# A change to a kernel

A Trainium2 kernel in raw Bass. Each change is traced through the code before it is run; then its result is given, and at the end why.

## The inputs

From the reference program:

~~~python
D_MODEL = 2048
BATCH = 1
SEQ = 512
DEPTH = 2
GRID_W = 64
CTX_LEN = 256
D_MIX = D_MODEL
D_CONV = D_MIX // 4
D_ATTN = D_MIX // 2
D_POOL = D_MIX // 4
N_HEADS = 8
V_DIM = D_ATTN // N_HEADS
QK_DIM = V_DIM // 2
ATTN_SCALE = QK_DIM ** -0.5
Q_BLOCK = 128
CONV_W = 3
POOL_WINDOWS = (2, 4, 8, 16)
N_POOL_GROUPS = 4
POOL_GROUP = D_POOL // N_POOL_GROUPS
ROPE_THETA = 10000.0
LN_EPS = 1e-5
RMS_EPS = 1e-5
DEEPNORM_ALPHA = (2 * DEPTH) ** 0.25
DEEPNORM_BETA = (8 * DEPTH) ** -0.25
SPLIT_SIZES = (D_CONV, D_CONV, D_CONV, D_CONV, D_ATTN, D_ATTN, D_ATTN, D_ATTN, D_POOL, D_POOL)
SPLIT_POINTS = tuple(int(s) for s in np.cumsum(SPLIT_SIZES)[:-1])
D_IN = sum(SPLIT_SIZES)
ATT_K_OFF = 4 * D_CONV + D_ATTN
ATT_V_END = 4 * D_CONV + 3 * D_ATTN
DEPTH_2 = 1
D_MIX_2 = D_MODEL
HEAD_DIM = 64
D_ATTN_2 = D_MIX_2 // 2
D_CONV_2 = D_MIX_2 - D_ATTN_2
N_Q_HEADS = D_ATTN_2 // HEAD_DIM
N_KV_HEADS = 4
GQA_GROUP = N_Q_HEADS // N_KV_HEADS
D_KV = N_KV_HEADS * HEAD_DIM
def setup_inputs(seed=0):
    out = dict(first_inputs(seed))
    for name, value in second_inputs(seed + 1).items():
        if name != "x":
            out[name + "_2"] = value
    return out
def setup_inputs(seed=0):
    import zlib
    import numpy as np
    out = dict(_drawn_inputs(seed))
    spreads = {}
    factors = {'ctx': 4.619,
     'b_mod': 6.473,
     'lam_q1': 8.0,
     'lam_k1': 8.0,
     'lam_q2': 8.0,
     'lam_k2': 8.0,
     'subln_g': 52.34,
     'pool_scale': 58.128,
     'sinks_2': 21.111,
     'rel_bias_2': 3.016}
    for name, (base, spread) in spreads.items():
        noise = np.random.default_rng([zlib.crc32(name.encode()), seed]).standard_normal(out[name].shape)
        drawn = base * np.exp(spread * noise) if base else spread * noise
        out[name] = __import__('jax').numpy.asarray(drawn.astype(out[name].dtype))
    for name, factor in factors.items():
        out[name] = (out[name] * factor).astype(out[name].dtype)
    return out
~~~

## The kernel

This version passes the check below. Parts that the changes do not touch are left out, as marked.

~~~python
import math
from contextlib import ExitStack
import numpy as np
import concourse.bass as bass
from concourse import mybir
F32 = mybir.dt.float32
F32R = mybir.dt.float32r
BF16 = mybir.dt.bfloat16
ALU = mybir.AluOpType
ACT = mybir.ActivationFunctionType
AX_X = mybir.AxisListType.X
P = 128
D = 2048
KT = D // P
SEQ, CTX = 512, 256
# ... lines 16 to 18 left out
PAD = max(WINDOWS) // 2
# ... lines 20 to 24 left out
BLOCK = 128
NEG = -3.0e38
MC = 512
MOD_KT = 2
MOD_TILES = KT // MOD_KT
MOD_COLS = MC // P
# ... lines 31 to 57 left out
M0_SLOTS = 4
# ... lines 59 to 69 left out
MOD_PARTS = 2 * MOD_TILES
MOD_LAYER = (0, 0, 1, 1, 2)
FIRST_OUT = {"c": [*range(11), 12, 13, 14, 11, 15], "a": [*range(11), 12, 13, 14, 15, 11]}
class At:
    def __init__(self, c, k=0, i=0):
        if isinstance(i, int):
            c, k, i = c + k * i, 0, 0
        self.c, self.k, self.i = c, k, i
    def __add__(self, n):
        return At(self.c + n, self.k, self.i)
    def __sub__(self, n):
        return self + -n
    @property
    def odd(self):
        assert self.k % 2 == 0
        return self.c % 2
    @property
    def half(self):
        assert self.k % 2 == 0
        return At(self.c // 2, self.k // 2, self.i)
    def times(self, n):
        return At(self.c * n, self.k * n, self.i)
    @property
    def val(self):
        return self.i * self.k + self.c if self.k else self.c
def build(nc, A, out):
    with ExitStack() as ctx:
        def sb(name, cols, dt=F32, rows=P):
# ... lines 98 to 101 left out
        def sem(name, credit=0):
            s = ctx.enter_context(nc.semaphore(name))
            credits[id(s)] = credit
            return s
# ... lines 106 to 112 left out
        xy = sb("xy", KT * SEQ)
# ... lines 114 to 117 left out
        ev = [sb(f"ev{n}", SEQ) for n in range(4)]
        evt = sb("evt", SEQ)
        work = sb("work", 4608)
        qb = sb("qb", SEQ)
        kb = sb("kb", CTX + 384)
        with nc.sbuf_tensor("c_ctx_row", [P, D], F32) as c_ctx_row:
# ... lines 124 to 129 left out
        modc = sb("modc", 5 * 48)
        csil = sb("csil", 48)
        ident = sb("ident", P)
        ones = sb("ones", P)
        edge = sb("edge", 4 * 16)
        lam = sb("lam", 2 * 8)
        sink = sb("sink", 16)
        small = sb("small", 32)
        msum = sb("msum", 2 * MOD_PARTS)
# ... lines 139 to 141 left out
        S = psum("S", 2048)
# ... lines 143 to 147 left out
        bias_row = kb[0:16, CTX:CTX + 384]
        mslot = (mraw[:, 0:MOD_KT * MC], mraw[:, MOD_KT * MC:])
        csil0 = rope[:, 0:KT * 32]
        mod0_sums, mod0_cols = misc, pv
        x_quarters = tuple(t.rearrange("p (k t) -> p k t", t=SEQ) for t in (gates[:, 0:4 * SEQ], c_ctx_row[:, 0:4 * SEQ]))
# ... lines 153 to 165 left out
        TOKENS = (slice(0, SEQ // 2), slice(SEQ // 2, SEQ))
# ... lines 167 to 180 left out
        y_pool_d = dram("y_pool_d", (P, 4, SEQ))
        m0_landed = [sem(f"m0_landed{n}") for n in range(4)]
        m0_used = sem("m0_used")
        m0_row = sem("m0_row")
# ... lines 185 to 190 stand in the diff
        u_ctx_ready = sem("u_ctx_ready")
        u_evac = sem("u_evac")
        y_pre = sem("y_pre")
        y_pool_st = sem("y_pool_st")
        y_pool_ld = sem("y_pool_ld")
# ... lines 196 to 215 left out
        consts = sem("consts")
        rope_land = sem("rope_land")
        late_consts = sem("late_consts")
        setup_act = sem("setup_act")
        setup_dve = sem("setup_dve")
        setup_pe = sem("setup_pe")
# ... lines 222 to 291 left out
        def shown(s, n):
            n = (n if isinstance(n, At) else At(n)) + credits[id(s)]
            assert n.c > 0 or n.k, "a wait for nothing"
            return n.val
        def grant(eng, *sems):
            for s in sems:
                eng.sem_inc(s, credits[id(s)])
        def vec(name, c=0, n=1):
            a = VEC_AT[name]
            return vecs[:, bass.ds(c + a, n)]
# ... lines 302 to 318 left out
        UPPER = KT * CTX
# ... lines 320 to 323 left out
        def early_place(q):
            at = UPPER * (q % 2)
# ... lines 326 to 372 left out
        def _(sp):
            def load(j, src):
                sp.wait_ge(lo_done, shown(lo_done, (j - 1).times(2)))
                sp.dma_start(raw[:, j.odd * D:(j.odd + 1) * D], src).then_inc(raw_landed[j.odd], 16)
            def stream(phase, w, t0):
# ... lines 378 to 380 left out
                        load(j_at(phase, i, p), w[bass.ds(i * tiles + (t0 + p), 1)])
                if n_iter == 1:
                    body(0)
# ... lines 384 to 404 stand in the diff
                s = e % M0_SLOTS
                if e >= M0_SLOTS:
                    sp.wait_ge(m0_used, shown(m0_used, e - M0_SLOTS + 1))
                sp.dma_start(xy[:, s * D:(s + 1) * D], A["wm0"][e:e + 1]).then_inc(m0_landed[s], 16)
# ... lines 409 to 412 left out
            loop(sp, 1, N_CONV, cconv)
# ... lines 414 to 423 left out
            at = 0
# ... lines 425 to 429 left out
            for h, first, last, done, n in ((0, 0, 8, x_ready, x_at + 8), (0, 8, KT, pool_out, KT - POOL_FIRST),
# ... lines 431 to 434 left out
                sp.wait_ge(done, shown(done, n))
                if done is pool_out:
                    sp.wait_ge(x_ready, shown(x_ready, x_at + POOL_FIRST))
                sp.dma_start(out[:, first:last, TOKENS[h]], xy3[:, first:last, TOKENS[h]]).then_inc(out_st, 16)
            sp.wait_ge(out_st, shown(out_st, 6 * 16))
        @block.gpsimd
        def _(pool):
            def mods(phase, i, tiles=range(MOD_TILES), per=MOD_TILES):
                sets, col = MOD_OF[phase]
                first = (3 * D // MC * MOD_LAYER[sets[0]] + col // MOD_COLS - 2 * D // MC) * MOD_TILES
                for t in tiles:
                    m = At(CHUNK0[phase] * MOD_TILES + t, per, i)
                    pool.wait_ge(mod_used, shown(mod_used, m - 1))
                    pool.sem_inc(pool_step, 1)
                    pool.dma_start(mraw[:, m.odd * MOD_KT * MC:(m.odd + 1) * MOD_KT * MC],
                                   A["wm"][bass.ds(i * per + (first + t), 1)]).then_inc(mraw_landed[m.odd], 16)
            def store_bias(n):
                pool.dma_start(bias_d[2 * n * P * 384:2 * (n + 1) * P * 384].rearrange("(h q n) -> h q n", q=P, n=384),
                               bias_row[2 * n:2 * (n + 1), :].unsqueeze(1).broadcast_to([2, P, 384])).then_inc(bias_st, 16)
            def head_step(c):
                def load_v(i, waits=True):
                    l = PASS[c] - 1
                    if waits:
                        pool.wait_ge(pv_done, shown(pv_done, At(8 * PASS[c], 1, i)))
                        pool.sem_inc(pool_step, 1)
                    pool.dma_start(vtok[:, SEQ:SEQ + CTX], v_ctx[l][bass.ds(i, 1)]).then_inc(v_ld, 16)
                def step(i, attn=True, attn2=True):
                    if c == "c":
                        mods("chead", i, range(MOD_TILES // 4), MOD_TILES // 4)
                    else:
                        mods(c + "head", i, range(2))
                        if attn:
                            pool.wait_ge(qk_ready, shown(qk_ready, At(8 * PASS[c], 1, i)))
                            pool.sem_inc(pool_step, 1)
                        pool.dma_start(k_raw, k_ctx[PASS[c] - 1][bass.ds(i, 1)]).then_inc(k_ld, 16)
                        mods(c + "head", i, range(2, MOD_TILES))
                    if c == "c":
                        pool.wait_ge(qk_ready, shown(qk_ready, At(1, 1, i)))
                        pool.sem_inc(pool_step, 1)
                        pool.dma_start(k_ctx[0][bass.ds(i, 1)], kb[:, 0:CTX]).then_inc(k_st, 16)
                        pool.wait_ge(vt_evac, shown(vt_evac, At(1, 1, i)))
                        pool.sem_inc(pool_step, 1)
                        pool.dma_start(v_ctx[0][bass.ds(i, 1)], vtok[:, 0:CTX]).then_inc(v_st, 16)
                        return
                    if attn:
                        load_v(i - 1, waits=attn2)
# ... lines 481 to 487 stand in the diff
                    load_v(N_HEADS - 1)
                    for n in range(N_HEADS - 2, N_HEADS):
                        store_bias(n)
# ... lines 491 to 494 left out
            def pool_weights(l):
                pool.dma_start(work[:, POOLW:POOLW + 512], A["pool_w"][l]).then_inc(pool_w_land, 16)
            def residual(c, phase, x):
                T = TOK.get(c, SEQ)
                def body(i, begun=False):
                    for p in range(4):
# ... lines 501 to 507 left out
                        pool.sem_inc(pool_step, 1)
                        pool.dma_start((qb, kb)[p % 2][:, 0:T],
                                       x[:, bass.ds(i * 4 + p, 1), :]).then_inc(xin_land[p % 2], 16)
                        if phase == "cout":
                            k = i * 4 + p
                            if k < KT // 2:
                                pool.dma_start(early_x(k), A["xT"][:, k]).then_inc(early_x_land, 16)
                            else:
                                pool.dma_start(late_x(k), A["xT"][:, k]).then_inc(x_land, 16)
# ... lines 517 to 519 left out
                elif phase == "aout":
# ... lines 521 to 523 left out
                    loop(pool, 0, 4, body)
            def store(c, dst, count):
                pool.wait_ge(x_ready, shown(x_ready, count))
                pool.dma_start(dst, xy3 if c != "c" else xy[:, KT * CTX:].rearrange("p (k t) -> p k t", t=CTX))\
                    .then_inc(x_st, 16)
            grant(pool, rest_done)
            pool.dma_start(vecs[:], A["vecs"]).then_inc(vecs_land, 16)
            for dst, src in ((ident[:], A["ident"]), (ev[2][:], A["lam"].partition_broadcast(P)),
                             (sink[:], A["sinks"].partition_broadcast(P)),
                             (ev[3][0:32, 0:16], A["rel_bias"]), (ev[3][0:32, 16:400], A["onehot"]),
                             (bias_row[:], A["negmask"])):
                pool.dma_start(dst, src).then_inc(consts, 16)
            pool.dma_start(edge[:], A["edge"]).then_inc(late_consts, 16)
            def c_row(v):
                for h in range(2):
                    row = csil_d[v:v + 1, P // 2 * h:P // 2 * (h + 1), :].rearrange("o p k -> (o p k)")
                    pool.dma_start(c_rows[v][h], row.partition_broadcast(P)).then_inc(c_land, 16)
            pool.wait_ge(setup_dve, shown(setup_dve, 1))
# ... lines 542 to 550 left out
            pool.dma_start(rope, A["rope"]).then_inc(rope_land, 16)
# ... lines 552 to 571 left out
            pool.dma_start(work[:, 0:KT * CTX].rearrange("p (k t) -> p k t", t=CTX), c1_d).then_inc(x_land, 16)
            pool.wait_ge(bias_st, shown(bias_st, 16 * N_HEADS))
            residual("a", "aout", A["xT"])
            def kv1_store(i):
                pool.wait_ge(acc_free, shown(acc_free, a_at("kv1", i, 1) + 1))
                pool.sem_inc(pool_step, 1)
                pool.dma_start(k_ctx[1][bass.ds(i, 1)], kb[:, 0:CTX]).then_inc(k_st, 16)
                pool.wait_ge(vt_evac, shown(vt_evac, At(VT0["kv1"] + 1, 1, i)))
                pool.sem_inc(pool_step, 1)
# ... lines 581 to 602 left out
            def biases(i):
                pool.wait_ge(b_used, shown(b_used, At(0, 1, i)))
                pool.sem_inc(pool_step, 1)
                for e in range(2):
                    rows = bass.AP(bias_d.tensor, i * (2 * P * 384) + (e * P * 384 + BLOCK - 1), [[383, P], [1, 256]])
                    pool.dma_start(ev[1][:, 256 * e:256 * e + 256], rows).then_inc(b_ld, 16)
# ... lines 609 to 625 left out
        def _(act):
            def f(out, in_, func=ACT.Copy, **kw):
                return nc.scalar.activation(out, in_, func, **kw)
# ... lines 629 to 643 left out
            def modulate_pair(c, src, T, scale, bias, i, normed=None, to=whole):
                for s in range(2):
# ... lines 646 to 651 left out
                    f(inputs(c, h_hi, k), src(k), ACT.Identity, scale=scale(k), bias=bias(k)).then_inc(hhi_done, 1)
# ... lines 653 to 922 left out
            def inverse_deviation(c, to=t2):
# ... lines 924 to 926 left out
                f(to[:], t2[:], ACT.Exp, scale=-0.5).then_inc(ln_sd, 1)
            def squares_to_add(c, T, g, base=0):
                to = norm_buffers(c)[3]
                act.wait_ge(sq_added, shown(sq_added, At(D_AT[c], 4, g)))
                for n in range(4):
                    act.wait_ge(d_ready, shown(d_ready, At(D_AT[c] + n + 1, 4, g)))
                    f(to[n][:, 0:T], part(c, base + g * 4 + n, T), ACT.Square).then_inc(sq_ready, 1)
            def deviation(c, T, count):
# ... lines 935 to 939 left out
                f(var[:, 0:T], var[:, 0:T], ACT.Exp, scale=-0.5).then_inc(ln_sd, 1)
            def norm_affine(c, T, layer, first=0, last=KT):
                def body(i):
                    act.wait_ge(n_ready, shown(n_ready, At(LN_AT[c] + 1, 1, i)))
                    f(part(c, i, T), part(c, i, T), ACT.Identity, scale=vec(f"ln_g{layer}", i),
                      bias=vec(f"ln_b{layer}", i)).then_inc(x_ready, 1)
                loop(act, first, last, body)
# ... lines 947 to 978 stand in the diff
            mod0_row(2)
            hi(At(2))
            early_high(2)
            mod0_row(3)
            hi(At(3))
            mod0_row(4)
            early_high(3)
            mod0_row(5)
            hi(j_at("cconv", 0, 0))
            context_quarter(0)
            mod0_row(6)
            context_quarter(1)
            act.wait_ge(u_ctx_ready, shown(u_ctx_ready, 1))
            act.wait_ge(m0_used, shown(m0_used, M0_STEPS - M0_SLOTS + 1))
# ... lines 993 to 1000 left out
            for g in range(4):
                f(u_padded(True)[:, g, PAD:PAD + SEQ], S[:, SEQ * g:SEQ * (g + 1)]).then_inc(u_evac, 1)
# ... lines 1003 to 1066 left out
            def first_taps(c, done):
                act.wait_ge(conv_done, shown(conv_done, done + CONV0["glu"]))
                f(tile(xy, c + 8, SEQ), work[:, 0:SEQ], ACT.Identity, scale=vec("dw", c * TAPS), bias=vec("dw_b", c))
                f(t2[:], work[:, 1:1 + SEQ], scale=vec("dw", c * TAPS + 1)).then_inc(taps_begun, 1)
# ... lines 1071 to 1129 left out
            def attn2(i, proj=True, attn=True, silu=False, gate=True):
                for p in range(2):
# ... lines 1132 to 1154 left out
                    if attn and p == 1:
                        for e in range(2):
                            act.wait_ge(t2_done, shown(t2_done, At(e - 1, 2, i)))
                            f(s2[e][:, P:1024], S[:, 1024 * e + P:1024 * (e + 1)]).then_inc(t2_evac, 1)
# ... lines 1159 to 1174 left out
            def pw(i):
                for t in range(2):
                    j = j_at("pw", i, t)
                    hi(j + 1)
                    for s in range(2):
# ... lines 1180 to 1187 left out
                        f(ev[s][:], acc[a.odd][:, :], ACT.Identity,
                          bias=vec("b_pw", i * 4 + m)).then_inc(acc_free, 1)
                for s in range(4):
                    f(tile(h_hi, i * 4 + s, SEQ), tile(xy, i * 4 + s, SEQ)).then_inc(hhi_done, 1)
# ... lines 1192 to 1197 left out
            for k in (6, 7):
                act.wait_ge(old_ready, shown(old_ready, 8 * ST_NO["g"] + k + 1))
                act.wait_ge(ssq_added, shown(ssq_added, 16 * ST_NO["g"] + k + 3))
                f(ev[(k + 6) % 4][:], tile(xy, k, SEQ), ACT.Square).then_inc(ssq_ready, 1)
            def new_square(h, m):
# ... lines 1203 to 1205 left out
                f(ev[n % 4][:, TOKENS[h]], tile(xy, 14 + m, SEQ)[:, TOKENS[h]], ACT.Square).then_inc(ssq_ready, 1)
            def last_inverse(h):
# ... lines 1208 to 1212 left out
                f(last_dev[h], t2[:, TOKENS[h]], ACT.Exp, scale=-0.5).then_inc(ln_sd, 1)
            def last_affine(h, first, last):
                for k in range(first, last):
                    x = tile(xy, k, SEQ)[:, TOKENS[h]]
                    act.wait_ge(n_ready, shown(n_ready, LN_AT["g"] + KT * h + k + 1))
                    f(x, x, ACT.Identity, scale=vec("ln_g2", k), bias=vec("ln_b2", k)).then_inc(x_ready, 1)
# ... lines 1219 to 1227 left out
        def _(pe):
            mm = nc.tensor.matmul
# ... lines 1230 to 1246 left out
            UPPER_FIRST = [*range(KT // 2, KT), *range(KT // 2)]
            def weight_tile(j, a, T, h, first=False, beside=None, at=0, beside_n=3, ks=range(KT)):
                pe.wait_ge(acc_free, shown(acc_free, a - 1))
                product(acc[a.odd][:, 0:T], j, ks, split_before=h if first else None,
                        beside=beside, at=at, beside_n=beside_n).then_inc(tile_done, 1)
# ... lines 1252 to 1271 left out
                        pair_block(o, j_at("cconv", 0, 0), H_AT["c.h"], t, k)
            def early_block(q, t, n, of_x):
                j = At(q)
                if n == 0 and t % 2 == 0:
# ... lines 1276 to 1281 stand in the diff
                begins, ends = (q, n) == (0, 0), (q, n) == (3, 3)
                if not of_x:
                    begins = begins and t % 2 == 0
                mm(o, w_hi[:, w], h_hi[:, x], start=begins, stop=False, skip_group_check=not of_x)
                mm(o, w_hi[:, w], h_lo[:, x], start=False, stop=False, skip_group_check=not of_x)
                last = mm(o, w_lo[:, w], h_hi[:, x], start=False, stop=ends, skip_group_check=not of_x)
                if n == 3 and of_x == (q == 3) and t == 1:
                    last.then_inc(half_done, 1)
                if n == 3 and of_x == (q == 3) and t == 3:
                    last.then_inc(tile_done, 1)
                if ends and not of_x and t == 3:
                    last.then_inc(u_ctx_ready, 1)
            def first_pair(j, a, T, h, at=0, beside=None):
# ... lines 1295 to 1297 left out
                def block(t, k):
                    pair_block(o, j, h, t, k, at)
# ... lines 1300 to 1304 left out
                        if beside is not None:
                            beside()
                    if k >= lag:
                        block(1, k - lag)
# ... lines 1309 to 1328 stand in the diff
                pe.wait_ge(box_ready, shown(box_ready, n + 1))
                if n == 0:
                    pe.wait_ge(pool_w_land, shown(pool_w_land, 16))
# ... lines 1332 to 1336 left out
                mm(early_mix[:, 0:T], work[:, POOLW + P * g:POOLW + P * (g + 1)], early_d[:, 0:T],
# ... lines 1338 to 1360 left out
            def heads(c):
# ... lines 1362 to 1408 left out
                def mean_squares(i, osq):
                    pe.wait_ge(osq_done, shown(osq_done, At(h0, 1, i)))
                    mm(misc[:, 0:T], ones[:], osq[:, 0:T], start=True, stop=True).then_inc(ms_done, 1)
                def ctx_step(i, attn=True, norm=True):
                    for p in range(4):
                        early = isinstance(i, int) and i < 4 and p == 3
# ... lines 1415 to 1445 left out
                def step(i, proj=True, attn=True, norm=True, norm2=True):
# ... lines 1447 to 1461 left out
                    for p in range(4):
                        at, n = (phase, i) if proj else (c + "pool", 0)
# ... lines 1464 to 1502 left out
            def project_out(c, phase, last_head=None):
                T = TOK.get(c, SEQ)
                def first_tile():
                    j, a = j_at(phase, 0, 0), a_at(phase, 0, 0)
                    at, o = UPPER if c == "c" else 0, acc[a.odd][:, 0:T]
# ... lines 1508 to 1523 left out
                def body(i, beside=None, beside_n=3, last=False, tiles=range(4)):
                    for p in tiles:
                        weight_tile(j_at(phase, i, p), a_at(phase, i, p), T, H_AT[c + ".y"], p == 0,
                                    beside=beside if p == 0 else None, at=UPPER if c == "c" else 0, beside_n=beside_n,
                                    ks=UPPER_FIRST if c in "ca" and last and p == 3 else range(KT))
# ... lines 1529 to 1560 left out
            def last_deviation_sums(h):
                pe.wait_ge(dsum_ready, shown(dsum_ready, ST_NO["g"] + h + 1))
                mm(last_sums[h][0], ones[:], t1[:, TOKENS[h]], start=True, stop=True).then_inc(stat_done, 1)
                pe.wait_ge(ssum_ready, shown(ssum_ready, ST_NO["g"] + h + 1))
                mm(last_sums[h][1], ones[:], ssq[:, TOKENS[h]], start=True, stop=True).then_inc(stat_done, 1)
            def deviation_sums(c):
                pe.wait_ge(dsum_ready, shown(dsum_ready, ST_NO[c] + 1))
                mm(stats[0], ones[:], t1[:], start=True, stop=True).then_inc(stat_done, 1)
                pe.wait_ge(ssum_ready, shown(ssum_ready, ST_NO[c] + 1))
                mm(stats[1], ones[:], ssq, start=True, stop=True).then_inc(stat_done, 1)
            def mean(c, T):
                pe.wait_ge(rsum_ready, shown(rsum_ready, LN_NO[c] + 1))
                mm(pv[:, 0:T], ones[:], t1[:, 0:T], start=True, stop=True).then_inc(mean_done, 1)
            def added_squares_sum(c, T):
                _, squares, bank, _ = norm_buffers(c)
                pe.wait_ge(sqsum_ready, shown(sqsum_ready, SQ_AT[c] + 1))
                mm(bank[:, 0:T], ones[:], squares[:, 0:T], start=True, stop=True).then_inc(sq_used, 1)
            grant(pe, half_done, tile_done, s_ready, t_done, pv_done, vt_done, sq_used, pv2_done)
# ... lines 1579 to 1596 stand in the diff
                        early_block(*b)
                    at = to
            for b in early[at:]:
                early_block(*b)
            mod0_transposes(M0_GROUPS - 1)
# ... lines 1602 to 1718 left out
        def _(dve):
            tt, ts, stt = nc.vector.tensor_tensor, nc.vector.tensor_scalar, nc.vector.scalar_tensor_tensor
            phases_done = [0]
            def phase_done(name):
                dve.drain()
                dve.sem_inc(dve_phase, 1)
                assert DVE_PHASES[phases_done[0]] == name, name
                phases_done[0] += 1
            def lo(j, halves=(0, 1)):
                for h in halves:
                    dve.wait_ge(hi_done, shown(hi_done, j.times(2) + (h + 1)))
                    s = slice(j.odd * D + h * D // 2, j.odd * D + (h + 1) * D // 2)
                    tt(w_lo[:, s], raw[:, s], w_hi[:, s].bitcast(F32), ALU.subtract).then_inc(lo_done, 1)
# ... lines 1732 to 1757 left out
            def mod_tiles(phase, i, tiles):
                sets, _ = MOD_OF[phase]
                for t in tiles:
# ... lines 1761 to 1767 left out
                    def add(v, q, n, to):
                        at = MOD_PARTS * v + t * D // 2 // n + q
# ... lines 1770 to 2024 left out
            def early_pool(n):
                if n:
# ... lines 2027 to 2029 left out
                    to = u_padded(True)[:, g, PAD:PAD + SEQ] if is_x else part("c", 12 + g, CTX)
# ... lines 2031 to 2051 left out
            def box_means(box, d, T, g):
# ... lines 2053 to 2056 left out
                src, n, dst = 0, 1, 1
                while n < w:
# ... lines 2059 to 2061 left out
                    src, n, dst = dst, 2 * n, (2 if dst == 1 else 1)
# ... lines 2063 to 2097 left out
            def project_out(c, phase, alpha, which=None):
# ... lines 2099 to 2155 left out
                def last_tiles():
# ... lines 2157 to 2164 left out
                    def evacuated(h, m):
                        a, cols = a_at(phase, 3, 2 + m), TOKENS[h]
# ... lines 2167 to 2171 left out
                    def squares(h):
                        dve.drain()
                        dve.sem_inc(dsum_ready, 1)
# ... lines 2175 to 2177 left out
                        dve.sem_inc(ssum_ready, 1)
                    def variance(h):
                        cols = TOKENS[h]
# ... lines 2181 to 2183 left out
                        dve.sem_inc(last_rest_ready, 1)
# ... lines 2185 to 2211 left out
                    for k in range(DVE_LAST, KT):
                        x = part(c, k)[:, TOKENS[1]]
                        ts(x, x, vec("ln_g2", k), vec("ln_b2", k), ALU.mult, ALU.add).then_inc(dve_out, 1)
                if c == "c":
# ... lines 2216 to 2218 left out
                    dve.sem_inc(rsum_ready, 1)
                else:
# ... lines 2221 to 2226 left out
                    dve.sem_inc(rsum_ready, 1)
# ... lines 2228 to 2234 left out
                    dve.sem_inc(dsum_ready, 1)
# ... lines 2236 to 2239 left out
                    dve.sem_inc(ssum_ready, 1)
                phase_done(phase)
            def finish_stats(c):
# ... lines 2243 to 2248 left out
                stt(t2[:], stats[1], 1.0 / D, t2[:], ALU.mult, ALU.subtract).then_inc(dev_ready, 1)
# ... lines 2250 to 2285 left out
            nc.vector.memset(csil0, 0.0)
# ... lines 2287 to 2289 left out
            dve.wait_ge(setup_act, shown(setup_act, 1))
            stt(t2[:, 0:48], t1[:, 0:48], 1.0, vec("c0", 0, 48), ALU.add, ALU.mult)
            dve.drain()
            ts(csil[:], t2[:, 0:48], 0.5, None, ALU.mult)
            ts(csil0.rearrange("p (k n) -> p n k", n=32)[:, 0:2, :],
               t2[:, 0:2 * KT].rearrange("p (n k) -> p n k", n=2), 0.5, None, ALU.mult)
            dve.drain()
# ... lines 2297 to 2303 stand in the diff
                dve.drain()
                for w in range(2):
                    to = modc[:, 48 * w + 16 * what + 4 * Q:48 * w + 16 * what + 4 * (Q + 1)]
                    stt(to, part_sums.rearrange("p (s w) -> p w s", w=2)[:, w, :], float(what),
# ... lines 2308 to 2316 stand in the diff
                        last = stt(h_lo[:, to], x, mod(m, 1, k), h_hi[:, to].bitcast(F32), ALU.mult, ALU.subtract)
                    last.then_inc(e_lo, 1)
# ... lines 2319 to 2330 stand in the diff
                s = vec(f"subln{l}")
                ts(s, s, 1.0 - LAM_INIT[l], None, ALU.mult)
            dve.drain()
            for l in range(DEPTH):
                ts(lam[:, l:l + 1], lam[:, l:l + 1], -LAM_INIT[l], None, ALU.add)
# ... lines 2336 to 2348 stand in the diff
            lo(At(2))
            early_low(2)
            mod0_add(3)
            lo(At(3))
            mod0_add(4)
            early_low(3)
            mod0_add(5)
            lo(j_at("cconv", 0, 0))
            context_quarter(0)
            mod0_add(6)
# ... lines 2359 to 2368 left out
            for c, l in (("c", 0), ("a", 0), ("b", 1)):
# ... lines 2370 to 2413 left out
                if c == "b":
# ... lines 2415 to 2417 left out
                    dve.sem_inc(rest_ready, 1)
                    dve.wait_ge(stat_done, shown(stat_done, 2 * ST_NO["b"] + 2))
                    dve.wait_ge(mean_sq, shown(mean_sq, 1))
                    stt(t2[:], stats[1], 1.0 / D, t2[:], ALU.mult, ALU.subtract).then_inc(dev_ready, 1)
# ... lines 2422 to 2459 left out
            def glu(i, first=False):
                for ch in range(2):
# ... lines 2462 to 2466 left out
                    stt(work[:, TAPS - 1:TAPS - 1 + SEQ], evt[:], 1.0, ev[0][:], ALU.add, ALU.mult).then_inc(conv_done, 1)
# ... lines 2468 to 2488 left out
            def conv_silu(i):
                for s in range(2):
                    dve.wait_ge(th_done, shown(th_done, At(s - 1, 2, i)))
                    u = tile(xy, i * 2 + (6 + s), SEQ)
                    stt(u, ev[2 * s][:], 1.0, u, ALU.add, ALU.mult).then_inc(u2_ready, 1)
            def gate2(i):
                dve.wait_ge(acc_free, shown(acc_free, a_at("attn2", i, 1) + 1))
                stt(tile(xy, i, SEQ), evt[:], 1.0, ev[3][:], ALU.add, ALU.mult).then_inc(gate_used, 1)
            def attn2(i, proj=True, attn=True, silu=False, gate=True):
                B = ev[1][:, :].rearrange("p (e k) -> p e k", e=2)
                for p in range(2):
# ... lines 2500 to 2503 left out
                    if attn and p == 0:
                        dve.wait_ge(b_ld, shown(b_ld, At(0, 32, i)))
                        dve.wait_ge(pv2_done, shown(pv2_done, At(-1, 1, i)))
                        for e in range(2):
# ... lines 2508 to 2514 left out
                            if e == 1:
                                dve.sem_inc(b_used, 1)
# ... lines 2517 to 2571 left out
def rope_tables():
# ... lines 2573 to 2575 left out
    rows, cols = (t // 64).astype(np.float32), (t % 64).astype(np.float32)
# ... lines 2577 to 2581 left out
def edge_table():
    T = 64
    out = np.zeros((4, 16), np.float32)
    for g, w in enumerate(WINDOWS):
        for e in range(16):
            t = e if e < 8 else T - 16 + e
            lo, hi = max(t - w // 2, 0), min(t + w - w // 2, T)
# ... lines 2589 to 2601 left out
def kernel(x, c, ctx, c_ctx, w_mod, b_mod, w_in, conv_w, lam_q1, lam_k1, lam_q2, lam_k2, subln_g,
# ... lines 2603 to 2606 left out
    def cols(a):
        return np.asarray(a).reshape(-1, P).T
    def tiles(w):
        w = np.asarray(w)
        k, n = w.shape
        return w.reshape(k // P, P, n // P, P).transpose(2, 1, 0, 3).reshape(n // P, P, k)
    def tokens(a):
        return np.ascontiguousarray(np.asarray(a)[0].T.reshape(KT, P, -1).transpose(1, 0, 2))
    def by_group(t, pool=(0, 1)):
        order = [g + 4 * p for g in range(4) for p in (0, 2, 1, 3)]
# ... lines 2617 to 2622 stand in the diff
        w = np.asarray(w)
        w = w.reshape(KT, P, -1).transpose(2, 1, 0).reshape(-1, MOD_COLS, P, 2, D // 2)
        return w.transpose(0, 1, 3, 2, 4).reshape(-1, P, D // 2)
    heads2 = [4 * (2 * pair + e) + g for pair in range(2) for g in range(4) for e in range(2)]
    head_cols = np.concatenate([np.arange(64 * h, 64 * h + 64) for h in heads2])
    w2 = np.asarray(w_in_2)[0]
# ... lines 2629 to 2631 left out
    weave = lambda *a: np.stack(a, axis=1).reshape(-1, P, D)
    pw = tiles(np.asarray(w_pw_2)[0]).reshape(4, 2, P, D // 2).transpose(0, 2, 1, 3).reshape(4, P, D)
# ... lines 2634 to 2639 left out
    vec = {"b_mod0": cols(b_mod[0]), "b_mod1": cols(b_mod[1]), "b_mod2": cols(b_ada_2),
# ... lines 2641 to 2643 left out
           "ln_g0": cols(ln_g[0]), "ln_g1": cols(ln_g[1]), "ln_g2": cols(ln_g_2),
           "ln_b0": cols(ln_b[0]), "ln_b1": cols(ln_b[1]), "ln_b2": cols(ln_b_2),
           "dw": np.asarray(conv_w_2)[0].reshape(TAPS, 8, P).transpose(2, 1, 0).reshape(P, 8 * TAPS),
           "dw_b": cols(conv_b_2), "cln_g": cols(conv_ln_g_2), "cln_b": cols(conv_ln_b_2), "b_pw": cols(b_pw_2),
           "c0": cols(c), "c1": cols(c_ctx), "c2": cols(c_2)}
    onehot, bar = distance_tables()
    wo0 = tiles(w_out[0])
    wo0[-1] = np.roll(wo0[-1], D // 2, axis=1)
    arrays = {
        "w0": np.concatenate([by_group(tiles(w_in[0]), (1,)), wo0]),
# ... lines 2654 to 2660 stand in the diff
        "vecs": np.concatenate([vec[n] for n, _ in VECS], axis=1),
        "lam": np.stack([lams[2 * a + s][l] for l in range(DEPTH) for a in range(2) for s in range(2)]).reshape(512),
        "sinks": np.asarray(sinks_2)[0][heads2],
        "rel_bias": np.asarray(rel_bias_2)[:, heads2],
        "pool_w": np.asarray(pool_w).transpose(0, 2, 1, 3).reshape(DEPTH, P, 512),
        "ident": np.eye(P, dtype=np.float32), "rope": rope_tables(), "edge": edge_table(),
# ... lines 2667 to 2676 left out
~~~

## The check

Each version is built for the chip and then run in the instruction-level simulator with its race detector on. The run must end, and the outputs must be finite and agree with the reference within bounds. A version can fail by a data race, a semaphore race, a deadlock, NaN or inf, wrong values, a read of memory that it has not written, or a refusal by the build. The simulator fills memory that was never written with NaN and refuses most reads of bytes that still belong to an earlier tile.

## Change 1, to the kernel above

~~~diff
--- before.py
+++ after.py
@@ -185,6 +185,7 @@
         m0_cols = sem("m0_cols")
         m0_sum = sem("m0_sum")
         m0_mod = sem("m0_mod")
+        bias_made = sem("bias_made")
         x0_landed = [sem(f"x0_landed{n}") for n in range(2)]
         e_hi = sem("e_hi")
         e_lo = sem("e_lo")
@@ -384,21 +385,22 @@
                 else:
                     loop(sp, 0, n_iter, body)
             w0, w1, w2 = A["w0"], A["w1"], A["w2"]
-            def load_x(q):
+            def load_x(q, first=0, last=4):
                 if q >= 2:
                     sp.wait_ge(e_lo, shown(e_lo, 4 * (q - 1)))
-                sp.dma_start(x_quarters[q % 2], A["xT"][:, 4 * q:4 * (q + 1)]).then_inc(x0_landed[q % 2], 16)
-                sp.dma_start(work[:, 4 * q * CTX:4 * (q + 1) * CTX].rearrange("p (k t) -> p k t", t=CTX),
-                             A["ctxT"][:, 4 * q:4 * (q + 1)]).then_inc(x0_landed[q % 2], 16)
-            EARLY_LOADS = {0: 0, 7: 1, 12: 2, 17: 3}
-            EARLY_X = {4: 0, 8: 1, 13: 2, 18: 3}
+                ks = slice(4 * q + first, 4 * q + last)
+                sp.dma_start(x_quarters[q % 2][:, first:last], A["xT"][:, ks]).then_inc(x0_landed[q % 2], 16)
+                sp.dma_start(work[:, ks.start * CTX:ks.stop * CTX].rearrange("p (k t) -> p k t", t=CTX),
+                             A["ctxT"][:, ks]).then_inc(x0_landed[q % 2], 16)
+            EARLY_LOADS = {2: 0, 7: 1, 12: 2, 17: 3}
+            EARLY_X = {2: (0, 0, 2), 4: (0, 2, 4), 8: (1,), 13: (2,), 18: (3,)}
             FIRST_LOADS = {25: 0, 29: 1}
             for e in range(M0_STEPS):
                 if e in EARLY_LOADS:
                     q = EARLY_LOADS[e]
                     load(At(q), A["wp0"][q:q + 1])
                 if e in EARLY_X:
-                    load_x(EARLY_X[e])
+                    load_x(*EARLY_X[e])
                 if e in FIRST_LOADS:
                     p = FIRST_LOADS[e]
                     load(j_at("cconv", 0, p), w0[p:p + 1])
@@ -481,7 +483,7 @@
                 step(0, attn=False)
                 step(1, attn2=False)
                 if c == "a":
-                    pool.wait_ge(setup_dve, shown(setup_dve, 3))
+                    pool.wait_ge(bias_made, shown(bias_made, 1))
                     for i in range(2, N_HEADS):
                         step(i)
                         store_bias(i - 2)
@@ -947,32 +949,37 @@
             grant(act, acc_free, exp_done, at_evac, var_ready, vt_evac, t2_evac)
             act.wait_ge(vecs_land, shown(vecs_land, 16))
             f(t1[:, 0:48], vec("c0", 0, 48), ACT.Tanh, scale=0.5).then_inc(setup_act, 1)
-            act.wait_ge(setup_dve, shown(setup_dve, 2))
-            f(small[:, 4:8], small[:, 0:4], ACT.Exp).then_inc(setup_act, 1)
             def mod0_row(g):
                 act.wait_ge(m0_used, shown(m0_used, 4 * (g + 1)))
                 if g >= 2:
-                    act.wait_ge(m0_cols, shown(m0_cols, g - 1))
+                    act.wait_ge(m0_cols, shown(m0_cols, g))
                 f(ev[g % 2][:], mod0_sums[:, :]).then_inc(m0_row, 1)
-            def early_high(q):
-                act.wait_ge(m0_mod, shown(m0_mod, q + 1))
-                act.wait_ge(x0_landed[q % 2], shown(x0_landed[q % 2], 32 * (q // 2 + 1)))
+            def mod0_half_row(h):
+                act.wait_ge(m0_used, shown(m0_used, 2 * (h + 1)))
+                f(ev[0][:, MC // 2 * h:MC // 2 * (h + 1)], mod0_sums[:, MC // 2 * h:MC // 2 * (h + 1)]).then_inc(m0_row, 1)
+            def early_high(q, first=0, last=4):
+                act.wait_ge(m0_mod, shown(m0_mod, q + 2 if q else last // 2))
+                act.wait_ge(x0_landed[q % 2], shown(x0_landed[q % 2], 16 * last if q == 0 else (0, 32, 96, 64)[q]))
                 if q >= 2:
                     act.wait_ge(tile_done, shown(tile_done, q - 1))
                 x_place, ctx_place = early_place(q)
-                for n in range(4):
+                for n in range(first, last):
                     k = 4 * q + n
                     f(h_hi[:, x_place(n)], x_quarters[q % 2][:, n, :], scale=mod(0, 1, k)).then_inc(e_hi, 1)
                     f(h_hi[:, ctx_place(n)], ctx_tile(k), scale=mod(1, 1, k)).then_inc(e_hi, 1)
             def context_quarter(q):
-                act.wait_ge(m0_mod, shown(m0_mod, 5 + q))
+                act.wait_ge(m0_mod, shown(m0_mod, 6 + q))
                 if q == 0:
                     act.wait_ge(tile_done, shown(tile_done, 3))
                 for i in range(2 * q, 2 * q + 2):
                     modulate_pair("c.h", ctx_tile, CTX, *by_set(1), i)
+            mod0_half_row(0)
             hi(At(0))
-            mod0_row(0)
-            early_high(0)
+            early_high(0, 0, 2)
+            mod0_half_row(1)
+            early_high(0, 2, 4)
+            act.wait_ge(setup_dve, shown(setup_dve, 2))
+            f(small[:, 4:8], small[:, 0:4], ACT.Exp).then_inc(setup_act, 1)
             mod0_row(1)
             hi(At(1))
             early_high(1)
@@ -1276,6 +1283,8 @@
                     pe.wait_ge(lo_done, shown(lo_done, j.times(2) + (1 + t // 2)))
                 if t == 0:
                     pe.wait_ge(e_lo, shown(e_lo, 4 * q + n + 1))
+                if (q, t, n, of_x) == (0, 3, 0, True):
+                    pe.wait_ge(bias_made, shown(bias_made, 1))
                 w = slice(j.odd * D + (4 * t + n) * P, j.odd * D + (4 * t + n + 1) * P)
                 x = early_place(q)[0 if of_x else 1](n)
                 o = S[:, SEQ * t:SEQ * (t + 1)] if of_x else acc[t // 2][:, CTX * (t % 2):CTX * (t % 2 + 1)]
@@ -1309,20 +1318,30 @@
             def mod0_step(e, slot):
                 g, part_k = e // 4, e % 4
                 pe.wait_ge(m0_landed[slot], shown(m0_landed[slot], 16 * (e // M0_SLOTS + 1)))
-                if g >= 1 and part_k == 0:
-                    pe.wait_ge(m0_row, shown(m0_row, g))
+                if g == 0:
+                    h, part_k = e // 2, e % 2
+                    to = mod0_sums[:, MC // 2 * h:MC // 2 * (h + 1)]
+                    for q in range(8):
+                        k, rows = 8 * part_k + q, slice(32 * (q % 4), 32 * (q % 4 + 1))
+                        last = mm(to[rows, :], csil0[:, 32 * k:32 * (k + 1)],
+                                  xy[:, slot * D + MC // 2 * q:slot * D + MC // 2 * (q + 1)],
+                                  start=part_k == 0 and q < 4, stop=part_k == 1 and q >= 4)
+                    last.then_inc(m0_used, 1)
+                    return
+                if part_k == 0:
+                    pe.wait_ge(m0_row, shown(m0_row, g + 1))
                 to = mod0_sums
                 for q in range(4):
                     k = 4 * part_k + q
                     last = mm(to[32 * q:32 * (q + 1), :], csil0[:, 32 * k:32 * (k + 1)],
                               xy[:, slot * D + MC * q:slot * D + MC * (q + 1)], start=part_k == 0, stop=part_k == 3)
                 last.then_inc(m0_used, 1)
-            def mod0_transposes(g):
+            def mod0_transposes(g, cols=range(MOD_COLS)):
                 to, row = mod0_cols, ev[g % 2]
-                pe.wait_ge(m0_row, shown(m0_row, g + 1))
+                pe.wait_ge(m0_row, shown(m0_row, g + 2 if g else cols.stop // 2))
                 if g >= 1:
-                    pe.wait_ge(m0_sum, shown(m0_sum, g))
-                for s in range(MOD_COLS):
+                    pe.wait_ge(m0_sum, shown(m0_sum, g + 1))
+                for s in cols:
                     last = nc.tensor.transpose(to[:, P * s:P * (s + 1)], row[:, P * s:P * (s + 1)], ident[:])
                 last.then_inc(m0_cols, 1)
             def early_product(n):
@@ -1579,18 +1598,20 @@
             pe.wait_ge(setup_dve, shown(setup_dve, 1))
             early = [(q, t, n, of_x) for q in range(3) for t in range(4) for n in range(4) for of_x in (True, False)]
             early += [(3, t, n, of_x) for of_x in (False, True) for t in range(4) for n in range(4)]
-            FIRST_EARLY, KEPT = 4, 5
+            early[0:32] = [(0, t, n, of_x) for first in (0, 2) for t in range(4) for n in (first, first + 1) for of_x in (True, False)]
+            FIRST_EARLY, KEPT = 2, 5
             at = 0
             for e in range(M0_STEPS):
-                if e and e % 4 == 0:
-                    mod0_transposes(e // 4 - 1)
-                mod0_step(e, e % M0_SLOTS)
-                if e == 1:
+                if e == 2:
+                    mod0_transposes(0, range(0, 2))
                     pe.wait_ge(consts, shown(consts, 6 * 16))
                     mm(S[0:16, 3 * SEQ:3 * SEQ + 384], ev[3][0:32, 0:16], ev[3][0:32, 16:400], start=True, stop=True)\
                         .then_inc(setup_pe, 1)
-                if e == FIRST_EARLY:
-                    pe.wait_ge(setup_dve, shown(setup_dve, 3))
+                if e == 4:
+                    mod0_transposes(0, range(2, 4))
+                elif e and e % 4 == 0:
+                    mod0_transposes(e // 4 - 1)
+                mod0_step(e, e % M0_SLOTS)
                 if e >= FIRST_EARLY:
                     to = (len(early) - KEPT) * (e - FIRST_EARLY + 1) // (M0_STEPS - FIRST_EARLY)
                     for b in early[at:to]:
@@ -2297,7 +2318,7 @@
             dve.sem_inc(setup_dve, 1)
             def mod0_add(g):
                 Q, what, part_sums = g % 4, 1 - g // 4, msum[:, 8 * (g % 2):8 * (g % 2 + 1)]
-                dve.wait_ge(m0_cols, shown(m0_cols, g + 1))
+                dve.wait_ge(m0_cols, shown(m0_cols, g + 2))
                 nc.vector.tensor_reduce(part_sums.rearrange("p (s w) -> p s w", w=2),
                                         mod0_cols[:, :].rearrange("p (s q n) -> p s n q", s=4, q=4)[:, :, 0:2, :],
                                         AX_X, ALU.add).then_inc(m0_sum, 1)
@@ -2308,9 +2329,23 @@
                         vec("b_mod0", 16 * what + 4 * Q, 4), ALU.add, ALU.add)
                 dve.drain()
                 dve.sem_inc(m0_mod, 1)
-            def early_low(q):
+            def mod0_half_add(h):
+                part_sums = msum[:, 4 * h:4 * (h + 1)]
+                dve.wait_ge(m0_cols, shown(m0_cols, h + 1))
+                nc.vector.tensor_reduce(part_sums.rearrange("p (s w) -> p s w", w=2),
+                                        mod0_cols[:, MC // 2 * h:MC // 2 * (h + 1)]
+                                        .rearrange("p (s q n) -> p s n q", s=2, q=4)[:, :, 0:2, :],
+                                        AX_X, ALU.add).then_inc(m0_sum, 1)
+                dve.drain()
+                for w in range(2):
+                    at = 48 * w + 16 + 2 * h
+                    stt(modc[:, at:at + 2], part_sums.rearrange("p (s w) -> p w s", w=2)[:, w, :], 1.0,
+                        vec("b_mod0", 16 + 2 * h, 2), ALU.add, ALU.add)
+                dve.drain()
+                dve.sem_inc(m0_mod, 1)
+            def early_low(q, first=0, last=4):
                 x_place, ctx_place = early_place(q)
-                for n in range(4):
+                for n in range(first, last):
                     k = 4 * q + n
                     for m, (to, x) in enumerate(((x_place(n), x_quarters[q % 2][:, n, :]), (ctx_place(n), ctx_tile(k)))):
                         dve.wait_ge(e_hi, shown(e_hi, 8 * q + 2 * n + m + 1))
@@ -2319,12 +2354,20 @@
             def context_quarter(q):
                 for i in range(2 * q, 2 * q + 2):
                     modulate_pair("c.h", ctx_tile, CTX, *by_set(1), i)
+            mod0_half_add(0)
+            lo(At(0))
+            early_low(0, 0, 2)
+            dve.wait_ge(setup_pe, shown(setup_pe, 1))
+            tt(bias_row[:], bias_row[:], S[0:16, 3 * SEQ:3 * SEQ + 384], ALU.add).then_inc(bias_made, 1)
+            mod0_half_add(1)
+            early_low(0, 2, 4)
             dve.wait_ge(consts, shown(consts, 6 * 16))
             pairs = ev[2][:, :].rearrange("p (a s d) -> p a s d", s=2, d=QK)
             t1p = t1[:, 0:256].rearrange("p (a d) -> p a d", d=QK)
             tt(t1p, pairs[:, :, 0, :], pairs[:, :, 1, :], ALU.mult)
             dve.drain()
             nc.vector.tensor_reduce(small[:, 0:4], t1p, AX_X, ALU.add).then_inc(setup_dve, 1)
+            mod0_add(1)
             dve.wait_ge(setup_act, shown(setup_act, 2))
             for l in range(DEPTH):
                 tt(lam[:, l:l + 1], small[:, 5 + 2 * l:6 + 2 * l], small[:, 4 + 2 * l:5 + 2 * l], ALU.subtract)
@@ -2336,13 +2379,7 @@
             for name in ("cln_g", "cln_b"):
                 s = vec(name, 0, 8)
                 ts(s, s, 0.5, None, ALU.mult)
-            dve.wait_ge(setup_pe, shown(setup_pe, 1))
-            tt(bias_row[:], bias_row[:], S[0:16, 3 * SEQ:3 * SEQ + 384], ALU.add).then_inc(setup_dve, 1)
-            lo(At(0))
             dve.wait_ge(late_consts, shown(late_consts, 16))
-            mod0_add(0)
-            early_low(0)
-            mod0_add(1)
             lo(At(1))
             early_low(1)
             mod0_add(2)
@@ -2617,6 +2654,8 @@
         order += [16 + h + 8 * p for h in range(8) for p in range(4)]
         order += [48 + g + 4 * p for g in range(4) for p in pool]
         return t[order]
+    def first_columns(w):
+        return w.reshape(2, 8, P, 3, 4, 2, MC // 2)[:, :, :, 1, 0].transpose(3, 0, 2, 1, 4).reshape(4, P, D)
     def by_quarter(t):
         return t.reshape(4, P, 4, D // 4).transpose(2, 1, 0, 3).reshape(4, P, D)
     def mod_weight(w):
@@ -2654,7 +2693,9 @@
         "wp0": by_quarter(tiles(w_in[0])[48:52]),
         "w1": np.concatenate([by_group(tiles(w_in[1])), tiles(w_out[1])]),
         "w2": np.concatenate([weave(ga, gb, gc), tiles(k2), tiles(v2), weave(q2, g2), pw, tiles(wo2)]),
-        "wm0": np.asarray(w_mod)[0].reshape(4, 4, P, 3, 4, MC)[:, :, :, 1::-1].transpose(3, 4, 0, 2, 1, 5).reshape(2 * KT, P, D),
+        "wm0": np.concatenate([first_columns(np.asarray(w_mod)[0]),
+                               np.asarray(w_mod)[0].reshape(4, 4, P, 3, 4, MC)[:, :, :, 1::-1].transpose(3, 4, 0, 2, 1, 5)
+                               .reshape(2 * KT, P, D)[4:]]),
         "wm": np.concatenate([mod_weight(np.asarray(w_mod)[0][:, 2 * D:]), mod_weight(w_mod[1]),
                               mod_weight(np.asarray(w_ada_2)[0])]),
         "xT": tokens(x), "ctxT": tokens(ctx),
~~~

### Trace

1. Hunks in order.
   - New semaphore `bias_made`.
   - SP: `load_x` takes `first,last`. Quarter 0 is split over e=2 and e=4, and the `wp0[0]` load moves from e=0 to e=2.
   - GpSimd: its wait becomes `bias_made`.
   - ACT: `mod0_half_row`, a split `early_high(0)`, shifted counts, and Exp moved later.
   - PE: a bias wait in `early_block`, half-width `mod0_step` for g=0, `mod0_transposes` with `cols`, reordered `early[0:32]`, `FIRST_EARLY=2`, and the transposes and bias matmul at e==2.
   - DVE: `mod0_half_add`, a split `early_low`, and a new order.
   - Host: `first_columns` and the new `wm0`.

2. Host layout. `first_columns` reshapes rows as part(2), q(8), P and columns as 3, 4, 2, 256 (product 6144). It picks what=1, Q=0 and gives (half, part, P, q, 256), reshaped to 4 x P x 2048. PE step e reads h=e//2, part_k=e%2, k=8*part_k+q and columns `slot*D+256*q`. These agree. The old array's `[4:]` keeps steps 4 to 31.

3. Accumulation in `mod0_sums`. Part 0 issues q=0..3 with start in four different quadrants, then q=4..7 add. Part 1 adds all eight. For h=1 the start clears bits over the whole bank, and the Trainium skill's PSUM page says only bits are cleared, not data. The columns of h=0 are finished by then, so their values stay.

4. Does step 2 write the `mod0_sums` bank while ACT reads half 0? At e==2 PE first runs `mod0_transposes(0, range(0, 2))`, which waits m0_row>=1, the increment on ACT's copy. Step 2 follows it. At e==4, `range(2, 4)` waits m0_row>=2, and step 4 waits `m0_row` g+1=2. Both are ordered.

5. Does the second transpose pair write the `mod0_cols` bank while DVE reduces the first? m0_row=2 comes from `mod0_half_row(1)`, which ACT issues after `early_high(0, 0, 2)`. That waits m0_mod>=1, which DVE raises after the reduce and a drain. The chain holds.

6. Later counts.
   - m0_cols is 1, 2 for the halves, then g+2. `mod0_row(2)` waits 2, which frees ev[0]; `mod0_row(3)` waits 3, group 1.
   - m0_row is g+2 after group g, so step g waiting g+1 sees the copy of g-1.
   - m0_sum likewise: transposes(1) wait 2.
   - m0_mod reaches 3 after group 1, as `early_high(1)` asks; `context_quarter(0)` waits 6, after group 4.

7. Half add: the view is s=2, q=4, n=32, which is 256 columns. It reduces to s=2, w=2, four columns at `msum[:, 4h:4h+4]`. The result goes to modc column 48w+16+2h with the `b_mod0` vector at 16+2h. This equals the old what=1, Q=0 target.

8. What does the earliest transpose read? It takes `row` (ev[0], ordered by m0_row) and `ident[:]`. `ident` is filled by a GpSimd DMA: `for dst, src in ((ident[:], A["ident"]), ...` with `.then_inc(consts, 16)`. Before the change PE waited `consts` 6*16 at e==1, and transposes began at e==4, behind that wait. Now the e==2 branch reads:
   `mod0_transposes(0, range(0, 2))`
   `pe.wait_ge(consts, shown(consts, 6 * 16))`
   The wait stands after the first use.

9. Could another wait cover `ident`? PE has waited `setup_dve` 1, `m0_landed[0]` and `m0_landed[1]` (SP DMAs), and m0_row 1. m0_row 1 comes from ACT, which waited `vecs_land` and m0_used 2. `vecs_land` is the preceding DMA on the GpSimd queue, not this one. The Trainium skill's DMA page says issue order does not order completions, and only the full semaphore count says data has landed. `setup_dve` 1 follows `setup_act` 1, itself behind `vecs_land`. DVE's printed `consts` wait comes later, after `early_low(0, 2, 4)`. A few setup lines near the csil0 memset are left out; no printed line before `setup_dve` 1 waits `consts`. So PE's read of `ident` is not ordered with the DMA write. Even if the DMA has landed, the accesses still race.

10. The x load semaphore. SP issues `load_x(0,0,2)` at e=2 (two DMAs on `x0_landed[0]`), then steps 2 and 3 with no m0_used wait, then `load_x(0,2,4)` at e=4 (two more on the same semaphore). The first m0_used wait comes only afterwards. ACT's `early_high(0,0,2)` waits 16*2=32. Four DMAs worth 64 may be in flight, so engine increments of the last two can fill 32 before the first two land. This is a second fault: the wait can be met by different increments. Later values are sound: q=1 waits 32, q=2 waits 96 after DMAs gated by `e_lo`, and q=3 waits 64.

11. Bias bank. The bias matmul writes `S` columns 1536 to 1919, and DVE adds from there with `bias_made`. The reordered list reaches (0,3,0,True) at index 12, and it waits `bias_made`. ev[3] is read after the `consts` wait. DVE's `bias_row` read follows `setup_pe`, itself behind `consts`. That access closes.

12. Deadlock. The list has 128 entries, and `to` is 4 at e=2, 8 at e=3, 12 at e=4, 16 at e=5 and 20 at e=6. Entries 0 to 15 need only n=0,1, hence the first half. Entries from 16 need the second half, whose transposes were issued at e=4. DVE's bias wait needs setup_pe from e=2, before any early block. `mod0_add(1)` needs transposes(1) at e=8; through e=7 only q=0 blocks have run (to=24). ACT's Exp waits setup_dve 2, which precedes `mod0_add(1)` on DVE. No cycle appears.

13. `early` starts: for each acc bank (0,t,0,False) with even t still precedes the odd one, and every n=0 precedes n=2. `half_done` at t=1, n=3 still follows the last use of t 0 and 1.

14. Weighing. Arithmetic, counts and bank ordering hold. Two missing orders remain: `ident` read before `consts`, and the 32 wait on `x0_landed[0]` shared by four DMAs. The `ident` read comes first in the run, since m0_mod 1, needed by `early_high`, depends on that transpose. It is unordered on every schedule, so the forecast is a data race on `ident`, with the semaphore race next.

Verdict before the run: it fails with a data race (chance of passing: 6 in 100).

### Result

The version failed with a data race.

~~~text
RaceCondition: Single-core race (core 0)
READ(ident) without proper synchronization with prior op WRITE(ident) that updates consts to 16, but this READ only waited on consts >= 0. The prior op is SDMA packets on SWDGE queue 0 (qPoolDynamic) engines 0,1,2,3,4,5,6,7,8,9,10,11,12,13,14,15 (#1 on engine 0).
Prior Instruction I-877 :  PL DMACopy out=[dt.float32@ident_set:[[128, 128], [1, 128]]] in=[dt.float32@in_ident_set:[[128, 128], [1, 128]]] queue=qPoolDynamic mode=Copy oob_is_err=True cce_op=AluOpType.bypass single_packet=False ant_dge_precooked=False  update:S[consts]+=16
Current Instruction I-5810 :  PE Matmult wait:S[m0_row]>=1 out=[dt.float32@pv_set:[[512, 128], [1, 128]]] in=[dt.float32@ident_set:[[128, 128], [1, 128]], dt.float32@ev0_set:[[512, 128], [1, 128]]] start_tensor_calc=True stop_tensor_calc=True is_transpose=True tile_size=(128, 128) tile_position=(0, 0) 
~~~

## Trying a fix

Steps 8 and 9 found it: I-5810, the first transpose, reads `ident` after `m0_row` 1 but with `consts` at 0, racing I-877. The repair waits first. Step 10's overlap on `x0_landed[0]` gets an SP wait for 32.

~~~diff
--- before.py
+++ after.py
@@ -389,4 +389,6 @@
                 if q >= 2:
                     sp.wait_ge(e_lo, shown(e_lo, 4 * (q - 1)))
+                if first:
+                    sp.wait_ge(x0_landed[q % 2], shown(x0_landed[q % 2], 16 * first))
                 ks = slice(4 * q + first, 4 * q + last)
                 sp.dma_start(x_quarters[q % 2][:, first:last], A["xT"][:, ks]).then_inc(x0_landed[q % 2], 16)
@@ -1604,6 +1606,6 @@
             for e in range(M0_STEPS):
                 if e == 2:
+                    pe.wait_ge(consts, shown(consts, 6 * 16))
                     mod0_transposes(0, range(0, 2))
-                    pe.wait_ge(consts, shown(consts, 6 * 16))
                     mm(S[0:16, 3 * SEQ:3 * SEQ + 384], ev[3][0:32, 0:16], ev[3][0:32, 16:400], start=True, stop=True)\
                         .then_inc(setup_pe, 1)
~~~

All six `consts` DMAs now land before any transpose. The second half of quarter 0 is issued after the 32 that ACT counts, so its increments cannot stand in for the first half's. Neither wait depends on PE, so no cycle is visible. The risk is an ordering that the old `setup_dve` 3 wait supplied to a left-out access. Chance of passing: 80 in 100.

The patched version passed the check.

The pass confirms that the two hunks together clear the check; neither was run alone, and the patched version was not run on a chip. In the try, "with `consts` at 0" is loose: the message's `consts >= 0` says that the read had waited for no count, not what value the semaphore held. The patch cures both faults. It orders somewhat more than they need: the first transposes wait for all six `consts` loads, and SP holds its queue at `e == 4` until the first pair lands. A separate semaphore for each would avoid that. The forecast's risk guessed at left-out lines.

## Why change 1 failed

The deciding rule is from the Trainium skill's DMA page: only the full completion increment shows that data has landed, and DMAs do not complete in issue order. Before the change the full `consts` wait stood at `e == 1` and the first transpose at `e == 4`, on the same queue.

For the split load, an increment that a wait does not count is safe when it is ordered after the wait or after the increments counted. The second pair was ordered after neither. Before the change quarter 0 was one pair under one wait for 32.

A chip has the same missing order, so a late `ident` load would give wrong modulation sums. How often it would be late is not run.

The trace in hindsight. The forecast was right: step 8 decided it, and step 9 excluded `vecs_land`, `setup_dve` and `m0_row` as cover. Step 9 rested partly on left-out setup lines; the message's "consts >= 0" settles that doubt.

Step 10's second fault stays unreported, since the first run stopped at the `ident` race and the patched version already mends both. By the counting rule it is real: ACT waits for 32 while increments worth 64 can be in flight. In the patched version SP waits for the counted 32 before it issues the second pair. The pass agrees with steps 3 to 7 and 11 to 13 on values, bank order and progress.

To carry over. When a change moves an instruction earlier on its queue, list every operand it reads, constants such as an identity included, and check that each one's landing is still ordered before it, by a wait on its own queue or by a chain through another engine that made that wait. When one load is split in two, check that a partial count on the shared semaphore cannot be filled by the later part.
